# A change to a kernel

A Trainium2 kernel in Tile. Each change is traced through the code before it is run; then its result is given, and at the end why.

## The inputs

From the reference program:

~~~python
D_MODEL = 1024
BATCH = 1
SEQ = 1024
DEPTH = 2
DEC_BATCH = 8
DEC_SEQ = 4
PAST_LEN = 1024
PAGE_SIZE = 128
N_MIXERS = 2
N_SWA = (DEPTH + 1) // 2
N_GDN = DEPTH // 2
SWA_HEADS = 16
SWA_KV_HEADS = 4
SWA_HEAD_DIM = 64
SWA_GROUP = SWA_HEADS // SWA_KV_HEADS
WINDOW = 128
SWA_BLOCK = WINDOW
SWA_Q_W = SWA_HEADS * SWA_HEAD_DIM
SWA_KV_W = SWA_KV_HEADS * SWA_HEAD_DIM
SWA_IN_W = 2 * SWA_Q_W + 2 * SWA_KV_W
SWA_SCALE = SWA_HEAD_DIM ** -0.5
GDN_QK_HEADS = 8
GDN_V_HEADS = 16
GDN_HEAD_DIM = 128
GDN_K_W = GDN_QK_HEADS * GDN_HEAD_DIM
GDN_V_W = GDN_V_HEADS * GDN_HEAD_DIM
GDN_CONV = 4
GDN_CONV_CH = 2 * GDN_K_W + GDN_V_W
GDN_IN_W = GDN_CONV_CH + GDN_V_W + 2 * GDN_V_HEADS
GDN_CHUNK = 64
EPS = 1e-6
kernel_name = 'hybrid_swa_sink_gdn_adaln_step'
_drawn_inputs = setup_inputs
def setup_inputs(seed: int = 0) -> dict:
    key = jax.random.key(seed)
    ks = jax.random.split(key, 24)
    f32 = jnp.float32
    def nrm(k, shape, s):
        return s * jax.random.normal(k, shape, f32)
    w_buf = min(WINDOW, PAST_LEN)
    dt = jnp.exp(jax.random.uniform(ks[17], (N_GDN, GDN_V_HEADS), f32, math.log(1e-3), math.log(1e-1)))
    return {
        'x_prompt': nrm(ks[0], (BATCH, SEQ, D_MODEL), 1.0),
        'x_sample': nrm(ks[1], (DEC_BATCH, DEC_SEQ, D_MODEL), 1.0),
        'cache_swa_k': nrm(ks[2], (N_SWA, DEC_BATCH, w_buf, SWA_KV_HEADS, SWA_HEAD_DIM), 1.0),
        'cache_swa_v': nrm(ks[3], (N_SWA, DEC_BATCH, w_buf, SWA_KV_HEADS, SWA_HEAD_DIM), 1.0),
        'state_gdn_conv': nrm(ks[4], (N_GDN, DEC_BATCH, GDN_CONV - 1, GDN_CONV_CH), 1.0),
        'state_gdn_s': nrm(ks[5], (N_GDN, DEC_BATCH, GDN_V_HEADS, GDN_HEAD_DIM, GDN_HEAD_DIM), 0.1),
        'c_prompt': nrm(ks[6], (BATCH, D_MODEL), 1.0),
        'c_sample': nrm(ks[7], (DEC_BATCH, D_MODEL), 1.0),
        'norm_g': 1.0 + nrm(ks[8], (DEPTH, D_MODEL), 0.02),
        'w_mod': nrm(ks[9], (DEPTH, D_MODEL, 3 * D_MODEL), 0.5 * D_MODEL ** -0.5),
        'b_mod': nrm(ks[10], (DEPTH, 3 * D_MODEL), 0.01),
        'swa_w_in': nrm(ks[11], (N_SWA, D_MODEL, SWA_IN_W), D_MODEL ** -0.5),
        'swa_sinks': nrm(ks[12], (N_SWA, SWA_HEADS), 0.5),
        'swa_w_out': nrm(ks[13], (N_SWA, SWA_Q_W, D_MODEL), SWA_Q_W ** -0.5),
        'gdn_w_in': nrm(ks[14], (N_GDN, D_MODEL, GDN_IN_W), D_MODEL ** -0.5),
        'gdn_conv_w': nrm(ks[15], (N_GDN, GDN_CONV, GDN_CONV_CH), GDN_CONV ** -0.5),
        'gdn_a_log': jnp.log(jax.random.uniform(ks[16], (N_GDN, GDN_V_HEADS), f32, 1.0, 16.0)),
        'gdn_dt_bias': dt + jnp.log(-jnp.expm1(-dt)),
        'gdn_o_norm_g': 1.0 + nrm(ks[18], (N_GDN, GDN_HEAD_DIM), 0.02),
        'gdn_w_out': nrm(ks[19], (N_GDN, GDN_V_W, D_MODEL), GDN_V_W ** -0.5),
        'final_norm_g': 1.0 + nrm(ks[20], (D_MODEL,), 0.02),
    }
def setup_inputs(seed=0):
    import zlib
    import numpy as np
    out = dict(_drawn_inputs(seed))
    spreads = {}
    factors = {'b_mod': 2.754, 'swa_sinks': 8.0, 'gdn_o_norm_g': 8.0, 'final_norm_g': 2.947}
    for name, (base, spread) in spreads.items():
        noise = np.random.default_rng([zlib.crc32(name.encode()), seed]).standard_normal(out[name].shape)
        drawn = base * np.exp(spread * noise) if base else spread * noise
        out[name] = __import__('jax').numpy.asarray(drawn.astype(out[name].dtype))
    for name, factor in factors.items():
        out[name] = (out[name] * factor).astype(out[name].dtype)
    return out
~~~

## The kernel

This version passes the check below. Parts that the changes do not touch are left out, as marked.

~~~python
import numpy as np
import concourse.bass as bass
import concourse.tile as tile
from concourse import mybir
F32 = mybir.dt.float32
F32R = mybir.dt.float32r
I32 = mybir.dt.int32
AF = mybir.ActivationFunctionType
ALU = mybir.AluOpType
AX = mybir.AxisListType
PSUM = bass.MemoryType.PSUM
DRAM = bass.MemoryType.DRAM
P = 128
D = 1024
KD = D // P
TP = 1024
NB = TP // P
DB = 8
DS = 4
TS = DB * DS
T = TP + TS
GRP = [(0, 384), (384, 768), (768, 1056)]
GW = 384
NEG = -1.0e30
EPS = 1e-6
HQ = 8
HV = 16
def constants():
    i = np.arange(P)
    blocks = {}
# ... lines 31 to 34 left out
    dist = P + i[:, None] - np.arange(2 * P)[None, :]
    blocks["wmask"] = np.where((dist >= 0) & (dist <= P), 0.0, NEG)
    t = i % DS
    dist = P + t[:, None] - np.arange(P + DS)[None, :]
    blocks["smask"] = np.where((dist >= 0) & (dist <= P), 0.0, NEG)
    blocks["lo32"] = (i[:, None] % 32 >= np.arange(32)[None, :]) * 1.0
# ... lines 41 to 49 stand in the diff
    for kv in range(4):
        for r in range(32):
            hsel[kv * 4 + (r % 16) // 4, 32 * kv + r] = 1.0
# ... lines 53 to 59 stand in the diff
        cols += v.shape[1]
    return np.concatenate(list(blocks.values()), axis=1).astype(np.float32), off
CONST, COFF = constants()
class K:
    pass
def f(ap):
    return ap.bitcast(F32)
def rsqrt(nc, pool, out, a, n, parts=P, tag="rsq"):
    w = pool.tile([P, n], F32, tag=tag + "w", name="rsw")[0:parts]
    t = pool.tile([P, n], F32, tag=tag + "t", name="rst")[0:parts]
    nc.vector.tensor_scalar(w.bitcast(I32), a.bitcast(I32), 1, None, ALU.arith_shift_right)
    nc.vector.tensor_scalar(w.bitcast(I32), w.bitcast(I32), -1.0, float(0x5F3759DF), ALU.mult, ALU.add)
    for it in range(3):
        nc.vector.tensor_tensor(t, w, w, ALU.mult)
        nc.vector.scalar_tensor_tensor(t, t, -0.5, a, ALU.mult, ALU.mult)
        nc.vector.scalar_tensor_tensor(out if it == 2 else w, t, 1.5, w, ALU.add, ALU.mult)
def rsqrt_pool(nc, pool, out, a, n, tag):
# ... lines 77 to 80 left out
    for it in range(3):
        nc.gpsimd.tensor_tensor(t, w, w, ALU.mult)
        nc.gpsimd.tensor_tensor(t, t, a, ALU.mult)
        nc.gpsimd.tensor_scalar(t, t, -0.5, 1.5, ALU.mult, ALU.add)
        nc.gpsimd.tensor_tensor(out if it == 2 else w, t, w, ALU.mult)
def body(tc, I, O, cst_ap, dbg=None):
    nc = tc.nc
    from contextlib import ExitStack
    es = ExitStack()
    cp = es.enter_context(tc.tile_pool(name="const", bufs=1, side="left"))
    sm = es.enter_context(tc.tile_pool(name="small", bufs=2, side="left"))
    hp = es.enter_context(tc.tile_pool(name="hp", bufs=1, side="left"))
    wp = es.enter_context(tc.tile_pool(name="wp", bufs=1, side="right"))
    dr = es.enter_context(tc.tile_pool(name="dr", bufs=1, space=DRAM))
    ps = tc.tile_pool(name="ps", bufs=1, space=PSUM)
    ps_guard, ps = ps, ps.__enter__()
    banks = {"pj": 6, "mi": 2}
    nkeep = COFF["wmask"][0]
    XB, FB = 14, 3
    def psb(tag="mi"):
        tag = tag if tag in banks else "mi" if "mi" in banks else "tr"
        return ps.tile([P, 512], F32, tag=tag, name="ps_" + tag, bufs=banks[tag])
    cT = cp.tile([P, KD, 32], F32, name="cT")
    gT = cp.tile([P, 2, KD], F32, name="gT")
    bT = cp.tile([P, 48], F32, name="bT")
    zp_guard = tc.tile_pool(name="zp", bufs=1, side="right")
    zp = zp_guard.__enter__()
    zo = zp.tile([P, KD, T], F32, name="zo")
    wq_guard = tc.tile_pool(name="wq0", bufs=1, side="right")
    wq = wq_guard.__enter__()
    xin_guard = tc.tile_pool(name="xin", bufs=1, side="right")
    xp = xin_guard.__enter__()
# ... lines 113 to 118 left out
    def wmod_load(i):
        wms = []
        for k in range(KD):
            wt = xp.tile([P, D], F32, tag="xt", name="wm0", bufs=XB)
            nc.sync.dma_start(wt.rearrange("p (j c) -> p j c", j=2),
                              I["w_mod"][0, k * P:(k + 1) * P, 0:2 * D].rearrange("p (j c) -> p j c", j=2)[:, :, 512 * i:512 * i + 512])
            wms.append([wt[:, j * 512:(j + 1) * 512] for j in range(2)])
        return wms
    xts = [xload(0)]
    cst = cp.tile([P, nkeep], F32, name="cst")
    nc.sync.dma_start(cst, cst_ap[:, 0:nkeep])
# ... lines 130 to 136 stand in the diff
    nc.sync.dma_start(rows[0:16], I["norm_g"].rearrange("l (k p) -> (l k) p", p=P))
    nc.sync.dma_start(rows[16:64], I["b_mod"].rearrange("l (k p) -> (l k) p", p=P))
    xts += [xload(t) for t in range(2, NB + 1)]
# ... lines 140 to 150 stand in the diff
        nc.vector.tensor_copy(cT[:, :, 0:9], pt[:, 0:KD * 16].rearrange("p (k c) -> p k c", c=16)[:, :, 0:9])
        pt = psb()
        nc.tensor.transpose(pt[:, 0:64], rows, ident[0:64, 0:64])
        nc.vector.tensor_copy(gT.rearrange("p l k -> p (l k)"), pt[:, 0:16])
# ... lines 155 to 178 stand in the diff
            bc = bT[:, 24 * l + 8 + 4 * j:24 * l + 12 + 4 * j]
            nc.vector.tensor_tensor(Sh[l][:, 4 * j:4 * j + 4, :], mv[:, :, 32 * q:32 * q + 9],
                                    bs.unsqueeze(2).to_broadcast([P, 4, 9]), ALU.add)
            sc = Sc[l][:, 4 * j:4 * j + 4, :]
            nc.vector.tensor_tensor(sc, mv[:, :, w // 2 + 32 * q:w // 2 + 32 * q + 9],
                                    bc.unsqueeze(2).to_broadcast([P, 4, 9]), ALU.add)
# ... lines 185 to 206 stand in the diff
            nc.scalar.copy(gp[:, j * 512:(j + 1) * 512], pg)
        return gp
    def rms_scale(xt, parts, pool):
        ss = sm.tile([P, 2], F32, tag="ss", name="ss")[0:parts]
        for hf in range(2):
            sq = pool.tile([P, 512], F32, tag={xp: "sq", x3: "y"}.get(pool, "fu"), name="sq", bufs=2)[0:parts]
            nc.scalar.activation(sq, xt[:, hf * 512:(hf + 1) * 512], AF.Square, accum_out=ss[:, hf:hf + 1])
        sv = sm.tile([P, 1], F32, tag="sv", name="sv")[0:parts]
        nc.vector.tensor_tensor(sv, ss[:, 0:1], ss[:, 1:2], ALU.add)
        nc.vector.tensor_scalar(sv, sv, 1.0 / D, EPS, ALU.mult, ALU.add)
        rs = sm.tile([P, 1], F32, tag="rs", name="rs")[0:parts]
        rsqrt(nc, sm, rs, sv, 1, parts)
        return rs
    def norm_rows(xt, t, pool):
        rs = rms_scale(xt, P if t < NB else TS, pool)
        nc.vector.tensor_scalar_mul(xt, xt, rs)
    def make_h(l, xn, t, hhi, hlo, pool):
        parts = P if t < NB else TS
        for kk in range(2):
            c0 = t * P
            fu = pool.tile([P, 4, P], F32, tag="fu", name="fu", bufs=2)
# ... lines 228 to 231 left out
            if t < NB:
                for q in range(4):
                    k = kk * 4 + q
                    if q % 2 == 0:
                        nc.scalar.activation(fu[:, q, :], pt[:, q * P:(q + 1) * P], AF.Identity,
                                             bias=Sh[l][:, k, 0:1], scale=Sc[l][:, k, 0:1])
# ... lines 238 to 240 left out
            else:
                for q in range(4):
                    k = kk * 4 + q
                    o3 = fu[:, q, 0:TS].rearrange("p (b t) -> p b t", t=DS)
                    nc.vector.tensor_tensor(o3, pt[:, q * TS:(q + 1) * TS].rearrange("p (b t) -> p b t", t=DS),
                                            Sc[l][:, k, 1:9].unsqueeze(2).to_broadcast([P, DB, DS]), ALU.mult)
                    nc.vector.tensor_tensor(o3, o3, Sh[l][:, k, 1:9].unsqueeze(2).to_broadcast([P, DB, DS]), ALU.add)
            fv = fu[:, :, 0:parts]
            hi = hhi[:, kk * 4:kk * 4 + 4, c0:c0 + parts]
# ... lines 250 to 259 stand in the diff
        else:
            hi, lo = alloc()
# ... lines 262 to 267 stand in the diff
    def tick(late, mm):
        for e in late:
            e[0] -= 1
        due = [e for e in late if e[0] <= 0]
        late[:] = [e for e in late if e[0] > 0]
# ... lines 273 to 280 stand in the diff
            for k in range(KD):
                hi, lo = halves[k // 4]
                for x, y in ((hi, hhi), (hi, hlo), (lo, hhi)):
                    mm = nc.tensor.matmul(pj, x[:, k % 4, :], y[:, k, a:b], start=(n == 0), stop=(n == 3 * KD - 1))
                    n += 1
                if k == 3:
                    tick(late_p, mm)
            evac(gi, a, b, pj)
# ... lines 289 to 364 stand in the diff
            hh = dp.tile([P, KD, T], F32, name="hh")
            nc.vector.tensor_tensor(hh, f(hhi), f(hlo), ALU.add)
            nc.sync.dma_start(dbg["hT"].rearrange("(k p) t -> p k t", p=P), hh)
    with tc.tile_pool(name="att", bufs=1, side="right") as at:
        nsel = COFF["selp"][0]
# ... lines 370 to 375 left out
        ktk = at.tile([P, 256], F32, name="ktk")
        kst = at.tile([TS, 256], F32, name="kst")
# ... lines 378 to 380 left out
        for pr in range(2):
            nc.vector.tensor_scalar_mul(nsk[:, pr], sk[:, pr * 8:pr * 8 + 8].rearrange("p (a g) -> p g a", a=2), -1.0)
        def kproj(pr):
            khh = [at.tile([P, T], F32R, tag=f"khh{a}", name=f"khh{a}") for a in range(2)]
            kll = [at.tile([P, T], F32R, tag=f"kll{a}", name=f"kll{a}") for a in range(2)]
            kx = at.tile([P, 160], F32, tag="kx", name="kx")
            def evac(gi, a0, b0, pj):
                for a in range(2):
                    own = slice(64 * a, 64 * a + 64)
                    oth = slice(64 - 64 * a, 128 - 64 * a)
                    src = pj[own]
                    nc.scalar.copy(khh[a][own, a0:b0], src)
                    nc.scalar.copy(khh[a][oth, a0:b0], src)
                    nc.vector.tensor_sub(kll[a][own, a0:b0], src, f(khh[a][own, a0:b0]))
                    nc.vector.tensor_sub(kll[a][oth, a0:b0], src, f(khh[a][own, a0:b0]))
                if gi == 2:
                    nc.scalar.copy(kx, pj[:, 896 - a0:1056 - a0])
                    for a in range(2):
                        nc.scalar.copy(kxs[:, 2 * pr + a, :], pj[64 * a:64 * a + 64, 1024 - a0:1056 - a0])
                    pt = psb()
                    nc.tensor.transpose(pt[:, 0:P], kx[:, 0:P], ident)
                    nc.tensor.transpose(pt[0:TS, P:2 * P], kx[:, P:160], ident)
                    nc.scalar.copy(ktk[:, pr * P:(pr + 1) * P], pt[:, 0:P])
                    nc.scalar.copy(kst[:, pr * P:(pr + 1) * P], pt[0:TS, P:2 * P])
            if pr == 0:
                for gi, (a, b) in enumerate(GRP):
                    evac(gi, a, b, fps[0][gi])
            else:
                project(win, [(0, 1024 + pr * P, P)], P, hhi, hlo, evac)
            return khh, kll
        def vproj():
            wvh = [at.tile([P, 4, 256], F32R, tag="prob", name="wvh", bufs=2) for _ in range(2)]
            def alloc(q):
                return (wvh[q // 2][:, 2 * (q % 2):2 * (q % 2) + 2, :],
                        at.tile([P, 2, 256], F32R, tag="pT", name="wvl", bufs=4))
            return [load_w([(0, 1280, 256)], win[:, 2 * q:2 * q + 2, :], 256, nk=2, alloc=lambda q=q: alloc(q))
                    for q in range(4)]
        def qproj(pr, g):
            qs = [at.tile([P, T], F32R, tag="qs", name="qs", bufs=6) for a in range(2)]
            def evac(gi, a0, b0, pj):
                for a in range(2):
                    own = slice(64 * a, 64 * a + 64)
                    oth = slice(64 - 64 * a, 128 - 64 * a)
                    nc.scalar.activation(qs[a][own, a0:b0], pj[own], AF.Copy, scale=0.125)
                    nc.vector.scalar_tensor_tensor(qs[a][oth, a0:b0], pj[own], 0.125, f(qs[a][own, a0:b0]),
                                                   ALU.mult, ALU.subtract)
                    if gi == 2:
                        nc.scalar.activation(
                            qxs[:, 2 * pr + a, :, 4 * g:4 * g + 4],
                            pj[own, 1024 - a0:1056 - a0].rearrange("p (b t) -> p b t", t=DS), AF.Copy, scale=0.125)
            if pr == 0 and g == 0:
# ... lines 432 to 438 stand in the diff
                s0 = 0 if n > 0 else P
                lgs = []
                mx = sm.tile([P, 4], F32, tag="mx", name="mx")
                sm4 = sm.tile([P, 4], F32, tag="sm4", name="sm4")
                nm = sm.tile([P, 4], F32, tag="nm", name="nm")
                e4 = sm.tile([P, 4], F32, tag="e4", name="e4")
                pr_t = at.tile([P, 4, 256], F32, tag="prob", name="prob", bufs=2)
                for gg in range(2):
                    lg = psb("lg")
                    for a in range(2):
                        ki = 1 + gg * 2 + a
                        o = lg[:, a * 256 + s0:(a + 1) * 256]
                        ks = slice((n - 1) * P + s0, (n + 1) * P)
# ... lines 452 to 468 left out
                ob = psb("ob")
# ... lines 470 to 491 left out
            def evac(gi, a0, b0, pj):
                th = at.tile([P, GW], F32, tag="th", name="th", bufs=2)[:, 0:b0 - a0]
                nc.scalar.activation(th, pj, AF.Tanh, scale=0.5)
                nc.vector.scalar_tensor_tensor(th, th, 1.0, pj, ALU.add, ALU.mult)
                e = min(b0, TP)
                zz = zo[:, j, a0:e]
                nc.vector.scalar_tensor_tensor(zz, th[:, 0:e - a0], 0.5, zz, ALU.mult, ALU.mult)
                if gi == 2:
                    nc.vector.tensor_scalar_mul(zss[:, j, :], th[:, TP - a0:T - a0], 0.5)
            project(win, [(64 * a, 1536 + ((2 * pr + a) * 4 + g) * 64, 64) for a in range(2)], P, hhi, hlo, evac)
        zss = at.tile([P, KD, TS], F32, name="zss")
        def sample_attention():
# ... lines 504 to 509 left out
            nc.tensor.matmul(pt[:, 0:1], C["hsel"][0:16, :], skc, start=True, stop=True)
            nc.vector.tensor_scalar_mul(ssk, pt[:, 0:1], -1.0)
            osb = psb("ob")
            osv = osb[:, 0:256].rearrange("p (r b q) -> p r b q", r=2, b=DB)
            for b in range(DB):
# ... lines 515 to 526 left out
                lg = psb("lg")[:, 0:P + DS]
# ... lines 528 to 534 left out
                nc.vector.tensor_tensor_reduce(out=sp, in0=lg, in1=C["smask"], scale=1.0, scalar=NEG,
                                               op0=ALU.add, op1=ALU.max, accum_out=mx)
# ... lines 537 to 552 left out
                for kv in range(4):
                    pr, a = kv // 2, kv % 2
                    r0 = 32 * kv + 16 * (b % 2)
# ... lines 556 to 558 left out
                    nc.tensor.matmul(o, vnew[:, kv * 64:(kv + 1) * 64], pT[0:DS, 1, r0:r0 + 16],
                                     start=False, stop=True, skip_group_check=True)
            for pr in range(2):
                for g in range(4):
                    nc.vector.tensor_copy(zo[:, pr * 4 + g, TP:T].rearrange("p (b t) -> p b t", t=DS),
                                          osv[:, pr, :, 4 * g:4 * g + 4])
        k0 = kproj(0)
        q0 = [qproj(0, 0)]
        ps_guard.__exit__(None, None, None)
# ... lines 568 to 573 stand in the diff
            parts = P if t < NB else TS
            pv = psb("pj")[0:parts, 0:256]
            n = 0
# ... lines 577 to 586 stand in the diff
        zproj(0)
        zproj(1)
# ... lines 589 to 600 left out
        nk = O["new_k_p"][0, 0].rearrange("s h d -> s (h d)")
# ... lines 602 to 617 left out
    h2hi = hp.tile([P, KD, T], F32R, tag="hhi", name="h2hi")
    h2lo = hp.tile([P, KD, T], F32R, tag="hlo", name="h2lo")
    wo_rows = I["swa_w_out"][0]
    with tc.tile_pool(name="wo", bufs=1, side="right") as wo, tc.tile_pool(name="x2", bufs=1, side="right") as x2:
# ... lines 622 to 624 left out
        for j in range(KD):
            pr, g = j // 4, j % 4
            for hf in range(2):
                raw = wp.tile([P, 512], F32, tag="wr", name="wr", bufs=4)
                for a in range(2):
                    hd = (2 * pr + a) * 4 + g
                    nc.sync.dma_start(raw[64 * a:64 * a + 64], wo_rows[hd * 64:hd * 64 + 64, hf * 512:(hf + 1) * 512])
# ... lines 632 to 638 stand in the diff
            xt = x2.tile([P, D], F32, tag="xt", name="xt", bufs=2)[0:parts]
            nc.sync.dma_start(xt, xp_rows[t * P:(t + 1) * P] if t < NB else xs_rows)
            ohl = []
            for kk in range(2):
                ohi = x2.tile([P, 4, P], F32R, tag=f"ohi{kk}", name="ohi")[:, :, 0:parts]
                olo = x2.tile([P, 4, P], F32R, tag=f"olo{kk}", name="olo")[:, :, 0:parts]
                zv = zo[:, 4 * kk:4 * kk + 4, cs]
                nc.scalar.copy(ohi, zv)
                nc.vector.tensor_sub(olo, zv, f(ohi))
# ... lines 648 to 654 stand in the diff
                ns = slice(hf * 512, (hf + 1) * 512)
                for k in range(KD):
                    ohi, olo = ohl[k // 4]
                    for x, y in ((ohi, whi), (olo, whi), (ohi, wlo)):
                        nc.tensor.matmul(pj, x[:, k % 4, :], y[:, k, ns], start=(n == 0), stop=(n == 23))
# ... lines 660 to 675 left out
    sm_first, sm_guard = sm, tc.tile_pool(name="small2", bufs=2, side="right")
    sm = sm_guard.__enter__()
# ... lines 678 to 694 left out
    with tc.tile_pool(name="ab", bufs=1, side="right") as ab:
# ... lines 696 to 701 left out
        pt = psb()
# ... lines 703 to 712 left out
        pt = psb()
# ... lines 714 to 730 left out
        nc.scalar.activation(e, e, AF.Exp, scale=-1.0)
# ... lines 732 to 751 left out
        pt = psb()
        nc.tensor.matmul(pt[:, 0:P], C["iu"], gflat, start=True, stop=True)
        nc.tensor.matmul(pt[:, P:2 * P], C["ones"], gflat, start=True, stop=True)
# ... lines 755 to 762 left out
        pt = psb()
        nc.tensor.transpose(pt[:, 0:P], gcf, ident)
        gct = ab.tile([P, P], F32, name="gct")
        nc.scalar.copy(gct, pt[:, 0:P])
        nc.sync.dma_start(gcr, gct)
    wq_guard.__exit__(None, None, None)
    ncp = O["new_conv_p"][0, 0]
    ncs = O["new_conv_s"][0].rearrange("b t c -> t b c")
    ps_guard.__exit__(None, None, None)
    ps_guard = tc.tile_pool(name="ps2", bufs=1, space=PSUM)
    ps = ps_guard.__enter__()
    banks = {"pj": 2, "tr": 1, "lg": 2, "ch": 3}
    with tc.tile_pool(name="g", bufs=1, side="right") as gp:
        gs_guard = tc.tile_pool(name="gs", bufs=1, side="right")
        gs = gs_guard.__enter__()
        wq_guard = tc.tile_pool(name="wq2", bufs=1, side="right")
        wq = wq_guard.__enter__()
        gj_guard = tc.tile_pool(name="gj", bufs=1, side="right")
        gj = gj_guard.__enter__()
# ... lines 782 to 784 left out
        def conv(ct, dst, done):
            prev = [None]
            cs = slice(ct * P, (ct + 1) * P)
            def evac(gi, a0, b0, pj):
# ... lines 789 to 806 left out
                    pt = psb("tr")
# ... lines 808 to 843 left out
                    def turn():
                        pt = psb("tr")
                        for c in range(n):
                            nc.tensor.transpose(pt[:, c * P:(c + 1) * P], u[:, c * P:(c + 1) * P], ident)
                        for c in range(n):
                            cc = a0 // P + c
                            nc.scalar.activation(vo[cc // 2][:, h, cc % 2, :], pt[:, c * P:(c + 1) * P], AF.Copy,
                                                 scale=irk[:, cc:cc + 1])
# ... lines 852 to 855 left out
            def evac(gi, a0, b0, pj):
                th = gj.tile([P, GW], F32, tag="th", name="th", bufs=2)[:, 0:b0 - a0]
                nc.scalar.activation(th, pj, AF.Silu)
                e = min(b0, TP)
                nc.sync.dma_start(zd[j * P:(j + 1) * P, a0:e], th[:, 0:e - a0])
                if gi == 2:
                    nc.sync.dma_start(smd[32 + j], th[:, TP - a0:T - a0])
            project(gin, [(0, 4096 + j * P, P)], P, h2hi, h2lo, evac)
        def solve(hq, st):
# ... lines 865 to 870 left out
                pt = psb("lg")
# ... lines 872 to 894 left out
            DP, UZ = st["DP"], st["UZ"] = [], []
# ... lines 896 to 914 left out
                    pk = psb("lg")
# ... lines 916 to 954 left out
                pmv = psb("lg").rearrange("p (q i) -> p q i", q=4)
# ... lines 956 to 961 left out
                    pz = psb("lg").rearrange("p (q i) -> p q i", q=4)
# ... lines 963 to 975 left out
                    pq = psb("ch")
# ... lines 977 to 982 left out
                py = psb("ch")
# ... lines 984 to 1004 left out
                po = psb("ch")
# ... lines 1006 to 1033 left out
                      pt = psb("ch")
# ... lines 1035 to 1061 left out
        x3 = es.enter_context(tc.tile_pool(name="x3", bufs=1, side="left"))
        w2 = I["gdn_w_out"][0].rearrange("(k p) c -> p k c", p=P)
        HK = HV // 2
# ... lines 1065 to 1070 left out
                    raw = wp.tile([P, 512], F32, tag="wr", name="wr", bufs=4)
# ... lines 1072 to 1074 left out
        def out_tokens(part, t, wh_, wl_, src, dst_rows, after=None):
# ... lines 1076 to 1081 left out
                of = x3.tile([P, 4, P], F32, tag="of", name="of", bufs=2)
# ... lines 1083 to 1089 left out
                pj = psb("pj")
# ... lines 1091 to 1106 left out
        whA = hp.tile([P, HK, D], F32R, tag="hhi", name="whA")
        wlA = hp.tile([P, HK, D], F32R, tag="hlo", name="wlA")
# ... lines 1109 to 1119 left out
        with tc.tile_pool(name="sg", bufs=1, side="left") as sg:
# ... lines 1121 to 1129 left out
            pk = [psb("lg") for _ in range(2)]
# ... lines 1131 to 1154 left out
    sm = sm_first
# ... lines 1156 to 1173 left out
    with tc.tile_pool(name="sl", bufs=1, side="left") as sl:
# ... lines 1175 to 1186 left out
            pt = psb("lg")
# ... lines 1188 to 1192 left out
            pt = psb("lg")
# ... lines 1194 to 1210 left out
            pt = psb("lg")
# ... lines 1212 to 1221 left out
            pt = psb("lg")
# ... lines 1223 to 1233 left out
        for i, src in enumerate((KH, QH)):
# ... lines 1235 to 1238 left out
        rsqrt(nc, sm, rkq, ssh, 8, tag="rkq_")
# ... lines 1240 to 1284 left out
        pt = psb("lg")
        nc.tensor.matmul(pt[:, 0:P], egt.to_broadcast([P, P]), ident, start=True, stop=True)
        nc.scalar.copy(gtb, pt[:, 0:P])
        pt = psb("lg")
# ... lines 1289 to 1293 left out
            pt = psb("lg")
# ... lines 1295 to 1302 left out
        rsqrt(nc, sm, fo, mo, 4, tag="foH_")
        nc.vector.tensor_tensor(oH, oH, fo.unsqueeze(2).to_broadcast([P, DS, P]), ALU.mult)
        pt = psb("lg")
# ... lines 1306 to 1314 left out
        rs = rms_scale(xt, parts, x3)
# ... lines 1316 to 1336 left out
                pu = psb("ch")
# ... lines 1338 to 1356 left out
        pj = psb("pj")[0:TS]
# ... lines 1358 to 1381 left out
def kernel(**inputs):
# ... lines 1383 to 1385 left out
    arrays, I, O = {}, {}, {}
# ... lines 1387 to 1389 left out
        I[name] = nc.dram_tensor("in_" + name, a.shape, mybir.dt.from_np(a.dtype), kind="ExternalInput").ap()
    arrays["in_cst"] = CONST
    cst_ap = nc.dram_tensor("in_cst", CONST.shape, F32, kind="ExternalInput").ap()
    for name, shape in _OUTS:
        O[name] = nc.dram_tensor("out_" + name, shape, F32, kind="ExternalOutput").ap()
# ... lines 1395 to 1398 left out
~~~

## The check

Each version is built for the chip and then run in the instruction-level simulator with its race detector on. The run must end, and the outputs must be finite and agree with the reference within bounds. A version can fail by a data race, a semaphore race, a deadlock, NaN or inf, wrong values, a read of memory that it has not written, or a refusal by the build. The simulator fills memory that was never written with NaN and refuses most reads of bytes that still belong to an earlier tile. Tile gives a tile its slot at its first write; tiles of one tag take their slots in the order in which the code first writes them, while other ready work may be reordered; a deadlock over slots is found when the kernel is built.

## Change 1, to the kernel above

~~~diff
--- before.py
+++ after.py
@@ -41,9 +41,10 @@
     selp = np.zeros((P, 2, P))
     sels = np.zeros((P, 2, TS))
     for j in range(2):
-        selp[32 * j, j, :] = 1.0
+        selp[[32 * j, 64 + 32 * j], j, :] = 1.0
         for b in range(DB):
-            sels[32 * j + 1 + b, j, b * DS:(b + 1) * DS] = 1.0
+            for r in (0, 64):
+                sels[r + 32 * j + 1 + b, j, b * DS:(b + 1) * DS] = 1.0
     blocks["selp"] = selp.reshape(P, -1)
     blocks["sels"] = sels.reshape(P, -1)
     hsel = np.zeros((P, P))
@@ -53,7 +54,9 @@
     blocks["hsel"] = hsel
     off, cols = {}, 0
     blocks["bsel"] = (i[:, None] % TS // DS == np.arange(DB)[None, :]) * 1.0
-    order = ["ident", "iu", "ones", "mku", "lo32", "bsel", "wmask", "smask", "hsel", "selp", "sels"]
+    blocks["fold64"] = (i[:, None] % 64 == np.arange(64)[None, :]) * 1.0
+    blocks["fold32"] = (i[:, None] % 32 == np.arange(32)[None, :]) * 1.0
+    order = ["ident", "iu", "ones", "mku", "lo32", "bsel", "fold32", "fold64", "wmask", "smask", "hsel", "selp", "sels"]
     blocks = {k: blocks[k] for k in order}
     for k, v in blocks.items():
         off[k] = (cols, v.shape[1])
@@ -130,7 +133,7 @@
     C = {k: cst[:, o:o + w] for k, (o, w) in COFF.items() if o < nkeep}
     ident = C["ident"]
     xts.append(xload(1))
-    craw = xp.tile([P, T], F32, tag="fu", name="craw", bufs=FB)[0:9, 0:D]
+    craw = xp.tile([P, D], F32, tag="fu", name="craw", bufs=FB)[0:9]
     nc.sync.dma_start(craw[0:1], I["c_prompt"])
     nc.sync.dma_start(craw[1:9], I["c_sample"])
     rows = xp.tile([64, P], F32, name="rows")
@@ -140,11 +143,11 @@
     wm_half = [wmod_load(0)]
     x3 = None
     def modulation_rows():
-        ce = xp.tile([P, T], F32, tag="fu", name="ce", bufs=FB)[0:9, 0:D]
+        ce = xp.tile([P, D], F32, tag="fu", name="ce", bufs=FB)[0:9]
         nc.scalar.activation(ce, craw, AF.Tanh, scale=0.5)
-        nc.vector.scalar_tensor_tensor(ce, ce, 1.0, craw, ALU.add, ALU.mult)
-        nc.vector.tensor_scalar_mul(ce, ce, 0.5)
-        nc.vector.memset(cT, 0.0)
+        nc.gpsimd.tensor_scalar(ce, ce, 0.5, 0.5, ALU.mult, ALU.add)
+        nc.gpsimd.tensor_tensor(ce, ce, craw, ALU.mult)
+        nc.gpsimd.memset(cT, 0.0)
         pt = psb()
         for k in range(KD):
             nc.tensor.transpose(pt[:, k * 16:k * 16 + 9], ce[:, k * P:(k + 1) * P], ident[0:9, 0:9])
@@ -155,24 +158,38 @@
         nc.vector.tensor_copy(bT, pt[:, 16:64])
     Sh = [cp.tile([P, KD, 9], F32, name=f"Sh{l}") for l in range(2)]
     Sc = [cp.tile([P, KD, 9], F32, name=f"Sc{l}") for l in range(2)]
-    modGt = cp.tile([64, 512], F32, name="modG")
+    modGt = cp.tile([P, 512], F32, name="modG")
     def wmod_tile(l, k, c0):
         wt = wp.tile([P, 512], F32, tag="wr", name="wmod", bufs=4)
         nc.sync.dma_start(wt, I["w_mod"][l, k * P:(k + 1) * P, c0:c0 + 512])
         return wt
     def modulation(l, load, js=(0, 1)):
+        step, end = modulation_steps(l, load, js)
+        for k in range(KD):
+            step(k)
+        return end
+    def modulation_steps(l, load, js):
         pm = psb("lg")
         nj = len(js)
-        for k in range(KD):
+        def step(k):
             for q, wt in enumerate(load(k)):
-                nc.tensor.matmul(pm[32 * q:32 * q + 32, :], cT[:, k, :], wt,
-                                 start=(k == 0), stop=(k == KD - 1), skip_group_check=True)
+                if nj == 1:
+                    q += 2 * (k % 2)
+                mm = nc.tensor.matmul(pm[32 * q:32 * q + 32, :], cT[:, k, :], wt,
+                                      start=(k <= 2 - nj), stop=(k >= KD - 3 + nj), skip_group_check=True)
+            return mm
+        return step, lambda: modulation_end(l, js, pm)
+    def modulation_end(l, js, pm):
+        nj = len(js)
         w = 64 * nj
-        ma = wp.tile([P, 512], F32, tag="wr", name="ma", bufs=4)[0:w]
-        nc.scalar.copy(ma, pm[0:w])
+        ma = wp.tile([P, 512], F32, tag="wr", name="ma", bufs=4)
+        nc.scalar.copy(ma, pm)
         mT = psb()
         for c in range(4):
-            nc.tensor.transpose(mT[:, c * w:(c + 1) * w], ma[:, c * P:(c + 1) * P], ident[0:w, 0:w])
+            if nj == 2:
+                mm = nc.tensor.transpose(mT[:, c * w:(c + 1) * w], ma[:, c * P:(c + 1) * P], ident)
+            else:
+                mm = nc.tensor.matmul(mT[:, c * w:(c + 1) * w], ma[:, c * P:(c + 1) * P], C["fold64"], start=True, stop=True)
         mv = mT[:, 0:4 * w].rearrange("p (c r) -> p c r", r=w)
         for q, j in enumerate(js):
             bs = bT[:, 24 * l + 4 * j:24 * l + 4 * j + 4]
@@ -185,22 +202,29 @@
             nc.vector.scalar_tensor_tensor(sc, sc, 1.0,
                                            gT[:, l, 4 * j:4 * j + 4].unsqueeze(2).to_broadcast([P, 4, 9]),
                                            ALU.add, ALU.mult)
+        return mm
     def modulation_gate(l):
         for j in range(2):
             c0 = 2 * D + 512 * j
             nc.sync.dma_start(modGt[32 * j:32 * j + 32], I["b_mod"][l:l + 1, c0:c0 + 512].partition_broadcast(32))
         pg = psb("lg")
-        for k in range(KD):
-            for j in range(2):
-                wt = wmod_tile(l, k, 2 * D + j * 512)
-                nc.tensor.matmul(pg[32 * j:32 * j + 32, :], cT[:, k, :], wt,
-                                 start=(k == 0), stop=(k == KD - 1), skip_group_check=True)
-        nc.vector.tensor_tensor(modGt, modGt, pg[0:64, :], ALU.add)
+        wts = {}
+        def load(k):
+            wts[k] = [wmod_tile(l, k, 2 * D + j * 512) for j in range(2)]
+        def step(k):
+            for j, wt in enumerate(wts.pop(k)):
+                r0 = 32 * j + 64 * (k % 2)
+                nc.tensor.matmul(pg[r0:r0 + 32, :], cT[:, k, :], wt, start=(k < 2), stop=(k >= KD - 2),
+                                 skip_group_check=True)
+        def end():
+            nc.vector.tensor_tensor(modGt[0:64], modGt[0:64], pg[0:64, :], ALU.add)
+            nc.scalar.copy(modGt[64:P], pg[64:P, :])
+        return load, step, end
     def gate_rows(sel, width, pool):
         gp = pool.tile([P, D], F32, name="gp", tag="gp")[0:width]
         o, w = COFF[sel]
-        selt = wp.tile([64, w], F32, tag="wr", name="selt", bufs=4)
-        nc.sync.dma_start(selt, cst_ap[0:64, o:o + w])
+        selt = wp.tile([P, w], F32, tag="wr", name="selt", bufs=4)
+        nc.sync.dma_start(selt, cst_ap[:, o:o + w])
         for j in range(2):
             pg = psb()[0:width]
             nc.tensor.matmul(pg, selt[:, j * width:(j + 1) * width], modGt, start=True, stop=True)
@@ -250,10 +274,13 @@
             lo = hlo[:, kk * 4:kk * 4 + 4, c0:c0 + parts]
             nc.scalar.copy(hi, fv)
             nc.vector.tensor_sub(lo, fv, f(hi))
-    def load_w(pieces, rows_ap, ncol, nk=4, alloc=None):
+    def load_raw(pieces, rows_ap, ncol, nk=4):
         raw = wp.tile([P, nk, ncol], F32, tag="wr", name="wr", bufs=4)
         for d0, s0, wd in pieces:
             nc.sync.dma_start(raw[:, :, d0:d0 + wd], rows_ap[:, :, s0:s0 + wd])
+        return raw
+    def split_w(raw, alloc=None):
+        nk, ncol = raw.shape[1:]
         if alloc is None:
             hi = wq.tile([P, nk, ncol], F32R, tag="wh", name="wh", bufs=3)
             lo = wq.tile([P, nk, ncol], F32R, tag="wl", name="wl", bufs=3)
@@ -262,6 +289,8 @@
         nc.scalar.copy(hi, raw)
         nc.gpsimd.tensor_sub(lo, raw, f(hi))
         return hi, lo
+    def load_w(pieces, rows_ap, ncol, nk=4, alloc=None):
+        return split_w(load_raw(pieces, rows_ap, ncol, nk), alloc)
     late_p, late_c = [], []
     def defer(late, ticks, fn):
         late.append([ticks, fn])
@@ -273,8 +302,9 @@
         for e in due:
             with tc.issue_after(mm.ins):
                 e[1]()
-    def project(w_rows, pieces, width, hhi, hlo, evac):
-        halves = [load_w(pieces, w_rows[:, 4 * q:4 * q + 4, :], width) for q in range(2)]
+    def project(w_rows, pieces, width, hhi, hlo, evac, halves=None):
+        if halves is None:
+            halves = [load_w(pieces, w_rows[:, 4 * q:4 * q + 4, :], width) for q in range(2)]
         for gi, (a, b) in enumerate(GRP):
             pj = psb("pj")[0:width, 0:b - a]
             n = 0
@@ -289,76 +319,123 @@
     hhi = hp.tile([P, KD, T], F32R, tag="hhi", name="hhi")
     hlo = hp.tile([P, KD, T], F32R, tag="hlo", name="hlo")
     win = I["swa_w_in"][0].rearrange("(k p) c -> p k c", p=P)
-    def turn_x(ts):
+    xss = sm.tile([P, NB + 1], F32, tag="xss", name="xss")
+    nc.gpsimd.memset(xss, 1.0)
+    sq = xp.tile([P, D], F32, name="sq")
+    sqs = []
+    for t in range(NB + 1):
+        parts = P if t < NB else TS
+        sqs.append(nc.scalar.activation(sq[0:parts], xts[t], AF.Square, accum_out=xss[0:parts, t:t + 1]))
+    def scale_x(ts):
         n = len(ts)
-        ss = sm.tile([P, 4], F32, tag="ss4", name="ss4")[:, 0:n]
-        if ts[-1] == NB:
-            nc.vector.memset(ss[:, n - 1:n], 1.0)
+        sv = sm.tile([P, 4], F32, tag="sv4", name="sv4")[:, 0:n]
+        nc.vector.tensor_scalar(sv, xss[:, ts[0]:ts[0] + n], 1.0 / D, EPS, ALU.mult, ALU.add)
+        rs = sm.tile([P, 4], F32, tag="rs4", name="rs4")[:, 0:n]
+        rsqrt(nc, sm, rs, sv, n, tag=f"rx{n}")
+        dgs = []
         for q, t in enumerate(ts):
             parts = P if t < NB else TS
-            sq = xp.tile([P, D], F32, tag=f"sq{t % 2}", name="sq")[0:parts]
-            if t % 2 == 0:
-                nc.scalar.activation(sq, xts[t], AF.Square, accum_out=ss[0:parts, q:q + 1])
-            else:
-                nc.vector.tensor_tensor_reduce(out=sq, in0=xts[t], in1=xts[t], scale=1.0, scalar=0.0, op0=ALU.mult,
-                                               op1=ALU.add, accum_out=ss[0:parts, q:q + 1])
-        sv = sm.tile([P, 4], F32, tag="sv4", name="sv4")[:, 0:n]
-        nc.vector.tensor_scalar(sv, ss, 1.0 / D, EPS, ALU.mult, ALU.add)
-        rs = sm.tile([P, 4], F32, tag="rs4", name="rs4")[:, 0:n]
-        rsqrt(nc, sm, rs, sv, n, tag=f"rx{n}")
+            dg = xp.tile([P, P], F32, tag="dg", name="dg", bufs=6)[0:parts, 0:parts]
+            last = nc.vector.tensor_scalar_mul(dg, ident[0:parts, 0:parts], rs[0:parts, q:q + 1])
+            dgs.append(dg)
+        return dgs, last
+    def turn_x(ts, dgs, after):
         for q, t in enumerate(ts):
             parts = P if t < NB else TS
-            dg = xp.tile([P, P], F32, tag="dg", name="dg", bufs=3)[0:parts, 0:parts]
-            nc.vector.tensor_scalar_mul(dg, ident[0:parts, 0:parts], rs[0:parts, q:q + 1])
             for kk in range(2):
                 pt = psb("pj")
                 for j in range(4):
                     k = kk * 4 + j
-                    nc.tensor.matmul(pt[:, j * parts:(j + 1) * parts], xts[t][:, k * P:(k + 1) * P], dg, start=True, stop=True)
+                    mm = nc.tensor.matmul(pt[:, j * parts:(j + 1) * parts], xts[t][:, k * P:(k + 1) * P], dgs[q],
+                                          start=True, stop=True)
                 src = pt[:, 0:4 * parts].rearrange("p (q t) -> p q t", q=4)
                 dst = zo[:, 4 * kk:4 * kk + 4, t * P:t * P + parts]
                 if kk == 0:
-                    nc.scalar.copy(dst, src)
+                    with tc.issue_after(sqs[min(t + 5, NB)].ins):
+                        nc.scalar.copy(dst, src)
                 else:
-                    nc.vector.tensor_copy(dst, src)
-    def shape_h(k):
-        fu = xp.tile([P, T], F32, tag="fu", name="fu", bufs=FB)
-        sc, sh = Sc[0][:, k], Sh[0][:, k]
-        fs = fu[:, TP:T].rearrange("p (b t) -> p b t", t=DS)
-        nc.vector.tensor_tensor(fs, zo[:, k, TP:T].rearrange("p (b t) -> p b t", t=DS),
-                                sc[:, 1:9].unsqueeze(2).to_broadcast([P, DB, DS]), ALU.mult)
-        nc.vector.tensor_tensor(fs, fs, sh[:, 1:9].unsqueeze(2).to_broadcast([P, DB, DS]), ALU.add)
-        if k % 2 == 0:
-            nc.scalar.activation(fu[:, 0:TP], zo[:, k, 0:TP], AF.Identity, bias=sh[:, 0:1], scale=sc[:, 0:1])
+                    with tc.issue_after(after.ins):
+                        nc.vector.tensor_copy(dst, src)
+        return mm
+    def shape_h(i):
+        k0 = 4 * i
+        for k in range(k0, k0 + 4):
+            fu = xp.tile([P, TP], F32, tag="fu", name="fu", bufs=FB)
+            sc, sh = Sc[0][:, k, 0:1], Sh[0][:, k, 0:1]
+            for c0, c1 in ((0, 512), (512, TP)) if k == k0 else ((0, TP),):
+                cs = slice(c0, c1)
+                if k % 2 == 0:
+                    nc.vector.tensor_scalar(fu[:, cs], zo[:, k, cs], sc, sh, ALU.mult, ALU.add)
+                else:
+                    nc.scalar.activation(fu[:, cs], zo[:, k, cs], AF.Identity, bias=sh, scale=sc)
+                last = nc.scalar.copy(hhi[:, k, cs], fu[:, cs])
+                (nc.vector if k % 2 == 0 else nc.gpsimd).tensor_sub(hlo[:, k, cs], fu[:, cs], f(hhi[:, k, cs]))
+            if k == k0:
+                ks, bc = slice(k0, k0 + 4), [P, 4, DB, DS]
+                fs = xp.tile([P, 4, TS], F32, tag="fs", name="fs")
+                f4 = fs.rearrange("p k (b t) -> p k b t", t=DS)
+                nc.gpsimd.tensor_tensor(f4, zo[:, ks, TP:T].rearrange("p k (b t) -> p k b t", t=DS),
+                                        Sc[0][:, ks, 1:9].unsqueeze(3).to_broadcast(bc), ALU.mult)
+                nc.gpsimd.tensor_tensor(f4, f4, Sh[0][:, ks, 1:9].unsqueeze(3).to_broadcast(bc), ALU.add)
+                nc.gpsimd.tensor_copy(hhi[:, ks, TP:T], fs)
+                nc.gpsimd.tensor_sub(hlo[:, ks, TP:T], fs, f(hhi[:, ks, TP:T]))
+        return last
+    def qpieces(pr, g):
+        return [(64 * a, ((2 * pr + a) * 4 + g) * 64, 64) for a in range(2)]
+    first = [[(0, 1024, P)], qpieces(0, 0)]
+    fps = []
+    def first_half(i, p_, kks):
+        hi, lo = fws[i][p_]
+        if i == 0 and kks[0] == 0:
+            fps.append([psb("pj")[:, 0:b - a] for a, b in GRP])
+        for kk in kks:
+            k = 4 * i + kk
+            for gi, (a, b) in enumerate(GRP):
+                for n, (x, y) in enumerate(((hi, hhi), (hi, hlo), (lo, hhi))):
+                    mm = nc.tensor.matmul(fps[p_][gi], x[:, kk, :], y[:, k, a:b], start=(k == 0 and n == 0),
+                                          stop=(k == KD - 1 and n == 2))
+        return mm
+    xb = [[0], [1, 2], [3, 4, 5], [6, 7, 8]]
+    nxt = scale_x(xb[0])
+    for i, ts in enumerate(xb):
+        dgs, last = nxt
+        if i < 3:
+            nxt = scale_x(xb[i + 1])
+        mm = turn_x(ts, dgs, nxt[1])
+        if i == 1:
+            with tc.issue_after(mm.ins):
+                modulation_rows()
+    fws = [[load_w(pieces, win[:, 0:4, :], P) for pieces in first], None]
+    wm_half.append(wmod_load(1))
+    raws = [load_raw(pieces, win[:, 4:8, :], P) for pieces in first]
+    modulation(0, lambda k: wm_half[0][k], (0,))()
+    hi_ = shape_h(0)
+    with tc.issue_after(hi_.ins):
+        fws[1] = [split_w(raw) for raw in raws]
+    order = [None]
+    def then(fn):
+        if order[0] is None:
+            order[0] = fn()
         else:
-            nc.vector.tensor_scalar(fu[:, 0:TP], zo[:, k, 0:TP], sc[:, 0:1], sh[:, 0:1], ALU.mult, ALU.add)
-        nc.scalar.copy(hhi[:, k], fu)
-        (nc.vector if k % 2 == 0 else nc.gpsimd).tensor_sub(hlo[:, k], fu, f(hhi[:, k]))
-    first = [[(0, 1024, P)], [(64 * a, 4 * a * 64, 64) for a in range(2)]]
-    fps = []
-    def first_half(i):
-        for p_, pieces in enumerate(first):
-            hi, lo = fws[i][p_]
-            if i == 0:
-                fps.append([psb("pj")[:, 0:b - a] for a, b in GRP])
-            for kk in range(4):
-                k = 4 * i + kk
-                for gi, (a, b) in enumerate(GRP):
-                    for n, (x, y) in enumerate(((hi, hhi), (hi, hlo), (lo, hhi))):
-                        nc.tensor.matmul(fps[p_][gi], x[:, kk, :], y[:, k, a:b], start=(k == 0 and n == 0),
-                                         stop=(k == KD - 1 and n == 2))
-    turn_x([0, 1])
-    modulation_rows()
-    turn_x([2, 3, 4])
-    turn_x([5, 6, 7, 8])
-    fws = [[load_w(pieces, win[:, 0:4, :], P) for pieces in first]]
-    wm_half.append(wmod_load(1))
-    fws.append([load_w(pieces, win[:, 4:8, :], P) for pieces in first])
-    for i in range(2):
-        modulation(0, lambda k: wm_half[i][k], (i,))
-        for k in range(4 * i, 4 * i + 4):
-            shape_h(k)
-        first_half(i)
+            with tc.issue_after(order[0].ins):
+                order[0] = fn()
+    step, end = modulation_steps(0, lambda k: wm_half[1][k], (1,))
+    for k in range(5):
+        then(lambda: step(k))
+    then(lambda: first_half(0, 0, (0,)))
+    then(lambda: step(5))
+    then(lambda: step(6))
+    then(lambda: first_half(0, 0, (1,)))
+    then(lambda: step(7))
+    then(lambda: first_half(0, 0, (2,)))
+    then(end)
+    then(lambda: first_half(0, 0, (3,)))
+    shape_h(1)
+    first_half(0, 1, range(4))
+    first_half(1, 0, range(4))
+    first_half(1, 1, range(4))
+    raws = [load_raw(qpieces(0, 1), win[:, 4 * q:4 * q + 4, :], P) for q in range(2)]
+    wq01 = [split_w(raw) for raw in raws]
     xin_guard.__exit__(None, None, None)
     if dbg is not None and "hT" in dbg:
         with tc.tile_pool(name="dbgp", bufs=1, side="right") as dp:
@@ -432,7 +509,7 @@
                 for gi, (a, b) in enumerate(GRP):
                     evac(gi, a, b, fps[1][gi])
             else:
-                project(win, [(64 * a, ((2 * pr + a) * 4 + g) * 64, 64) for a in range(2)], P, hhi, hlo, evac)
+                project(win, qpieces(pr, g), P, hhi, hlo, evac, wq01 if (pr, g) == (0, 1) else None)
             return qs
         def attend(pr, gh, qs, khh, kll):
             for n in range(NB):
@@ -568,6 +645,11 @@
         ps_guard = tc.tile_pool(name="ps1", bufs=1, space=PSUM)
         ps = ps_guard.__enter__()
         banks = {"pj": 3, "mi": 2, "lg": 2, "ob": 1}
+        load, step, end = modulation_gate(0)
+        for k in range(KD):
+            defer(late_p, k + 1, lambda k=k: load(k))
+            defer(late_p, k + 3, lambda k=k: step(k))
+        defer(late_p, 11, end)
         q0.append(qproj(0, 1))
         wv = vproj()
         for t in range(NB + 1):
@@ -577,10 +659,11 @@
             for k in range(KD):
                 hi, lo = wv[k // 2]
                 for x, y in ((hhi, hi), (hlo, hi), (hhi, lo)):
-                    nc.tensor.matmul(pv, x[:, k, t * P:t * P + parts], y[:, k % 2, :], start=(n == 0), stop=(n == 23))
+                    mm = nc.tensor.matmul(pv, x[:, k, t * P:t * P + parts], y[:, k % 2, :], start=(n == 0), stop=(n == 23))
                     n += 1
+                if k == 3:
+                    tick(late_p, mm)
             nc.scalar.copy(vsb[0:parts, t, :], pv)
-        modulation_gate(0)
         attend(0, 0, q0, *k0)
         q1 = [qproj(0, 2), qproj(0, 3)]
         attend(0, 1, q1, *k0)
@@ -632,7 +715,7 @@
                 cs = slice(hf * 512, (hf + 1) * 512)
                 nc.scalar.copy(whi[:, j, cs], raw)
                 nc.gpsimd.tensor_sub(wlo[:, j, cs], raw, f(whi[:, j, cs]))
-        modulation(1, lambda k: [wmod_tile(1, k, j * 512) for j in range(4)])
+        modulation(1, lambda k: [wmod_tile(1, k, j * 512) for j in range(4)])()
         for t in range(NB + 1):
             parts = P if t < NB else TS
             cs = slice(t * P, t * P + parts)
@@ -648,7 +731,11 @@
                 ohl.append((ohi, olo))
             if t == NB:
                 gate = gate_rows("sels", TS, x2)
-                modulation_gate(1)
+                load, step, end = modulation_gate(1)
+                for k in range(KD):
+                    load(k)
+                    step(k)
+                end()
             for hf in range(2):
                 pj = psb("pj")[0:parts]
                 n = 0
~~~

### Trace

1. The diff, in order.
- `constants`: `selp` and `sels` get a second copy of their rows 64 lower. New `fold64` and `fold32` stand before `wmask`, so `nkeep` grows by 96 columns.
- `craw`, `ce`: `fu` tiles of width D. SiLU is split between ScalarE and GpSimd, and `cT` is cleared on GpSimd.
- `modGt` becomes 128 rows. `modulation` is split into steps and an end, with even and odd k in separate quadrants when `nj == 1`.
- `modulation_gate` returns `load, step, end`. `gate_rows` contracts over 128 rows.
- `load_w` splits into `load_raw` (tag `wr`, 4 slots) and `split_w` (tags `wh`/`wl`, 3 each). `project` accepts `halves`.
- First phase: `xss`, `scale_x`, `turn_x`, `shape_h`, `first_half`, the `then` chain and `wq01`. Tags `dg`, `fu`, `pj`, `mi`, `wr`, `wh`.
- Attention phase: `modulation_gate(0)` is deferred through `late_p`, and the V loop now ticks.
- Output phase: `modulation(1, ...)()` and an inline gate for layer 1.

2. Constants. `fold64` precedes `wmask`, so `C` contains it and the DMA of `cst_ap[:, 0:nkeep]` writes it before use. The highest `sels` row is 64+32+1+7 = 104, inside 128. `fold32` has no printed user and is harmless.

3. Half modulation, `nj == 1`. `load(k)` gives two halves of one tile, shift and scale. At k=0 q is 0,1; at k=1 q becomes 2,3; k=7 uses 2,3. `start=(k <= 1)` opens each quadrant once and `stop` falls at k=6,7. Could the k=1 start erase the k=0 partial sum? The Trainium skill's PSUM page bounds the clear to bank × quadrants written, and quadrants 2,3 are not 0,1. All 128 rows of `pm` are written before `nc.scalar.copy(ma, pm)`. The fold yields `ma[n]+ma[n+64]`: shift at column 0, scale at 32, which is `w // 2`. With `nj == 2` only k=0 starts, q runs 0..3, and the full transpose with `ident` matches w=128. Values agree.

4. SiLU: `(0.5*tanh(c/2)+0.5)*c` equals the former expression. The GpSimd operands are in SBUF. `cT` is fully cleared before the vector copy of columns 0:9, and Tile tracks that overlap.

5. Gate values. Even k goes to rows 0..63 and odd k to 64..127. The bias is added only to rows 0..63, and `selp` sums rows 32j and 64+32j. Bias counted once, so the sum is right.

6. `scale_x`/`turn_x`. `xb` sizes are 1,2,3,3. `xss` is set to 1.0 first, so rows 32..127 of column 8 are defined. Tag `dg`: the first six tiles fill it, and the last three wait for diagonals of tokens 0,1,2. Those diagonals are read by matmuls whose `pj` evacuations wait at most for the `last` of group 2, which already holds slots. No cycle. At t=0 the scalar copy waits for `sqs[5]`, which needs only `xts[5]` and the shared `sq`; that closes too.

7. `first_half` and `wh`. Two `wh` tiles belong to `fws[0]`, the third to `fws[1][0]`, and the fourth waits for the release of `fws[0][0]` after `first_half(0, 0, (3,))`. Does that chain need the fourth tile? It needs `wm_half[1]`, `hhi` for k=0..3, and `ma` in `wr`. The `wr` order is a, b, c, d, then two `ma` tiles, which take the slots of a and b, already split. The chain closes. `fps` is appended only when `kks[0] == 0` with i=0, twice, filling six `pj` banks.

8. Deferred gate, ticks by hand. Entries are load(k) at k+1, step(k) at k+3, end at 11. `qproj(0, 1)` calls `project` with `wq01`, so it loads no `wr` tile. It ticks once per group, three times:
- tick 1: load(0), two `wr` tiles;
- tick 2: load(1), two more, four held;
- tick 3: in list order step(0), then load(2). step(0) frees two and load(2) takes them.
After `qproj(0, 1)`, load(1) and load(2) hold all four `wr` slots. Their readers step(1) and step(2) are due at ticks 4 and 5.

9. Next comes `wv = vproj()`. Each of its four `load_w` calls writes a fresh `raw` under `tag="wr", bufs=4`. In code order these first writes follow load(2). Can V raw 0 and 1 get slots before tick 4? The `wq01` raws are older and no longer count among the four. The only holders are the two pairs of load(1) and load(2), so a slot opens only after a matmul of step(1).

10. Where does step(1) run? Tick 4 is called in the V loop at t=0, `if k == 3: tick(late_p, mm)`, and `tick` wraps it in `with tc.issue_after(mm.ins)`. Both are TensorE instructions, so the edge binds: step(1) follows the t=0, k=3 matmul. That matmul reads `hi, lo = wv[k // 2]`, that is `wv[1]`, split from V raw 1.

11. The cycle: V raw 1 needs a `wr` slot; the slot needs step(1); step(1) is placed after the k=3 matmul; that matmul needs `wv[1]`, hence V raw 1. Could step(1) be hoisted as other ready work? The explicit edge forbids it. Could V raws pass load(1) or load(2)? First writes within one tag keep code order. Could load(2) be late enough to leave slots? It is due at the third tick, inside `qproj(0, 1)`. Step(2) comes at tick 5, later still. Nothing opens the cycle.

12. Remaining places. Twelve ticks (3+9) would cover `end` at 11, so `step` would not be rebound early. The `lg` slot of `pg` would be free of rivals until `attend`. The layer 1 gate alternates load and step, two tiles at a time, and has no such cycle. `modulation(1, ...)()` calls its end properly.

13. Weighing: values, PSUM quadrants and the first-phase slots hold. The one fault is the cycle over `wr` between the deferred gate loads and `vproj`. It depends on code order and an explicit edge, not timing, so it is met on every schedule. The forecast is a deadlock over slots found at build time.

Verdict before the run: it deadlocks (chance of passing: 4 in 100).

### Result

The version deadlocked.

~~~text
DeadlockException: Deadlock detected!
Tile wr_847 (needed by I-848, InstDMACopy from kernel.py::280) is waiting for a slot of tag 'wr' (without tag= or offset=, a tile's tag is its name) of pool 'wp' (bufs=4); all of that tag's slots are held by wmod_788, wmod_790, wmod_823, wmod_825.
Tile ps_lg_1149 (needed by I-1150, InstMatmult from kernel.py::530) is waiting for a slot of tag 'lg' of pool 'ps1' (bufs=2); all of that tag's slots are held by ps_lg_1142, ps_lg_739.
If the tiles on a line above must be live at the same time, raise bufs= for their tag or give some of them another tag.
  line 1482, in kernel: with tile.TileContext(nc) as tc:
~~~

## Trying a fix

Step 11 found this cycle: `wr_847` is likely V raw 0, and `wmod_788`, `wmod_790`, `wmod_823`, `wmod_825` are likely the tiles of load(1) and load(2); `ps_lg_739` is likely the unfinished `pg`. Writing the V raws before the ticking `qproj(0, 1)` breaks it.

~~~diff
--- before.py
+++ after.py
@@ -651,6 +651,6 @@
             defer(late_p, k + 3, lambda k=k: step(k))
         defer(late_p, 11, end)
+        wv = vproj()
         q0.append(qproj(0, 1))
-        wv = vproj()
         for t in range(NB + 1):
             parts = P if t < NB else TS
~~~

All four V raws now come before load(0) in tag `wr`, and their splits need no gate step. The t=0, k=3 matmul can then run, and step(1) frees slots for load(3). There are still 12 ticks, so `end` at 11 frees `pg` before `attend`. Tags `prob` and `pT` are filled earlier but have no rival before `attend`. The remaining risk is a later fault that the deadlock hid. Chance of passing: 87 in 100.

The patched version passed the check.

The patched version passed, which bears out that the `wr` cycle was the fault; it was not run on a chip. The patch cures it and keeps the deferred gate. The first gate loads now come after the V raws in `wr`. A separate tag for the deferred `wmod` tiles would also take the V raws out of the cycle, for more SBUF; it was not tried, and the printed lines do not show that it fits. That `prob` and `pT` have no rival before `attend` rests partly on left-out lines.

## Why change 1 failed

The deciding rule comes from the check's text: tiles of one tag are first written in code order, so a V raw cannot pass a gate load written before it. The original kernel was safe because `modulation_gate(0)` ran after the V loop and each `wmod_tile` was followed at once by its matmul, which needed nothing loaded later through `wr`.

On a chip. The build stops while the instructions are being ordered, so no program exists and nothing reaches a chip.

The trace in hindsight. The forecast of a deadlock was right, and steps 8 to 11 decided it.

Step 6 is false in two phrases, without effect. "wait at most for the `last` of group 2" omits the ScalarE copies, which follow `sqs[min(t + 5, NB)]`, so `sqs[7]` for token 2. "needs only `xts[5]` and the shared `sq`" omits `nc.gpsimd.memset(xss, 1.0)`, which writes the same accumulator columns.

The message lists no `dg`, `wh` or `pj` tile, and the patched version was built, which bears out the closures of steps 6 and 7. The failing version never ran, so the values of steps 3 to 5 were first tested by the patched version, whose outputs agree with the reference within the bounds.

To carry over. When loads and their readers are deferred onto ticks, count the slots of the shared tag still held after the last tick before the next user of that tag. If the later user needs more slots than are free, find the readers that release the held ones. Check that nothing these readers are placed after, such as the matmul that carries their tick, needs a tile which cannot be loaded until they have run.
